# A change to a kernel

A Trainium2 kernel in raw Bass. Each change is traced through the code before it is run; then its result is given, and at the end why.

## The inputs

From the reference program:

~~~python
D_MODEL = 1024
BATCH = 1
SEQ = 512
DEPTH = 2
NSA_HEADS = 8
NSA_KV_HEADS = 2
NSA_GROUP = NSA_HEADS // NSA_KV_HEADS
HEAD_DIM = 64
ROPE_DIMS = HEAD_DIM // 4
ROPE_THETA = 500000.0
CMP_BLOCK = 32
CMP_STRIDE = 16
CMP_HIDDEN = 2 * HEAD_DIM
SLC_BLOCK = 64
SLC_TOPK = 16
WINDOW = 512
Q_BLOCK = 128
SLC_Q_CHUNK = 32
NSA_WIDTH = NSA_HEADS * HEAD_DIM
KV_WIDTH = NSA_KV_HEADS * HEAD_DIM
S5_WIDTH = 256
S5_GROUP_CH = 16
S5_GROUPS = S5_WIDTH // S5_GROUP_CH
S5_STATE = 64
N_BRANCHES = 2
N_EXPERT_GROUPS = 4
EXPERTS_PER_GROUP = 8
N_EXPERTS = N_EXPERT_GROUPS * EXPERTS_PER_GROUP
EXPERT_TOP_K = 2
EXPERT_FF = 512
MOE_BLOCK = 128
RMS_EPS = 1e-6
NEG_BIG = -1e30
IN_COLS = NSA_WIDTH + 6 * KV_WIDTH + 3 * NSA_HEADS + S5_WIDTH + N_BRANCHES * D_MODEL
kernel_name = 'hybrid_nsa_s5_hiermoe_trunk'
~~~

The reference program's inputs, by name, type and shape:

~~~text
x: float32 [1, 512, 1024]
positions: int32 [1, 512]
norm_mix: float32 [2, 1024]
norm_ffn: float32 [2, 1024]
w_in: float32 [2, 1024, 3608]
q_gain: float32 [2, 64]
k_gain: float32 [2, 64]
cmp_k_pos: float32 [2, 32, 64]
cmp_k_w1: float32 [2, 2048, 128]
cmp_k_w2: float32 [2, 128, 64]
cmp_v_pos: float32 [2, 32, 64]
cmp_v_w1: float32 [2, 2048, 128]
cmp_v_w2: float32 [2, 128, 64]
s5_a_re: float32 [2, 16, 64]
s5_a_im: float32 [2, 16, 64]
s5_log_dt: float32 [2, 16]
s5_b_re: float32 [2, 16, 64, 16]
s5_b_im: float32 [2, 16, 64, 16]
s5_c_re: float32 [2, 16, 16, 64]
s5_c_im: float32 [2, 16, 16, 64]
s5_d: float32 [2, 256]
s5_glu: float32 [2, 256, 512]
proj_nsa: float32 [2, 512, 1024]
proj_s5: float32 [2, 256, 1024]
w_out: float32 [2, 1024, 1024]
router_group: float32 [2, 1024, 4]
router_group_bias: float32 [2, 4]
router_expert: float32 [2, 1024, 32]
router_expert_bias: float32 [2, 32]
expert_gate: float32 [2, 32, 1024, 512]
expert_up: float32 [2, 32, 1024, 512]
expert_down: float32 [2, 32, 512, 1024]
~~~

## The kernel

This version passes the check below. Parts that the changes do not touch are left out, as marked.

~~~python
from contextlib import ExitStack
import itertools
import numpy as np
import concourse.bass as bass
from concourse import mybir
F32 = mybir.dt.float32
I32 = mybir.dt.int32
BF16 = mybir.dt.bfloat16
ALU = mybir.AluOpType
ACT = mybir.ActivationFunctionType
AX = mybir.AxisListType
P = 128
D = 1024
S = 512
NT = S // P
KD = D // P
DEPTH = 2
HEADS = 8
KVH = 2
GRP = HEADS // KVH
DH = 64
HALF = 8
NCMP = 31
CSTR = 16
CBLK = 32
NST = 8
# ... lines 27 to 29 left out
CH = 2 * SCH
NE = 32
FF = 512
KF = FF // P
CAP = 64
# ... lines 35 to 48 left out
GATES = [0, 1, 2, 3, 8, 9, 10, 11, 12, 13, 14, 15, 4, 5, 6, 7]
CHUNKS = ([("w_in", C_Q, KD, CW), ("w_in", C_Q + CW, KD, CW), ("w_in", C_KS, KD, CW), ("w_in", C_U, KD, CW),
           ("w_in", C_KC, KD, CW)]
          + [("w_in", C_GA + CW * (g // 2), KD, CW) for g in GATES[::2]]
# ... lines 53 to 55 left out
RING_AT = [0, 1, 2] + [3, 3] + [(c + 2) % NRING for c in range(5, len(CHUNKS))]
# ... lines 57 to 66 left out
FILL = [("gate", i) for i in GATES[:12]] + [("z", m) for m in range(4)] + [("gate", i) for i in GATES[12:]]
FIDX = {g: i for i, g in enumerate(FILL)}
FLEN = [KD if g[0] == "gate" else 2 for g in FILL]
# ... lines 70 to 77 left out
NEAR = [(t, half) for t in range(4) for half in range(2)]
NEAR_BANK = [4, 0, 6, 2]
def fill_steps():
    at = list(itertools.accumulate(x for n in FILL_AT for x in (n, 1)))
    ends = [sum(FLEN[:i + 1]) - FILL_AHEAD for i in range(len(FILL))]
# ... lines 83 to 85 left out
def fills_ending(step):
    return [i for i in range(FILLED, len(FILL)) if FILL_STEP[i] == step]
# ... lines 88 to 90 left out
def head_cols(i):
    return slice((NCMP + 1) * i, (NCMP + 1) * (i + 1))
# ... lines 93 to 96 left out
def trunk(nc, a, out):
    with ExitStack() as ctx:
        def sb(name, shape, dt=F32):
            return ctx.enter_context(nc.sbuf_tensor(name, shape, dt))
        sems = {"mix": [], "exp": []}
        def sem(name, part="mix"):
            s = ctx.enter_context(nc.semaphore(name))
            if part:
                sems[part].append(s)
            return s
        x = sb("x", [P, NT, D])
        h = sb("h", [P, NT, D])
        hT = sb("hT", [P, KD, S])
        raw = h
        mergedT = hT
        spare_slot = sb("spare_slot", [P, KD * FF])
        KB = 256
        arena = sb("arena", [P, 130 * KB])
        decay = sb("decay", [P, NST])
        def view(at_kb, *shape):
            n = int(np.prod(shape))
            v = arena[:, int(at_kb * KB):int(at_kb * KB) + n]
            names = "abcd"[:len(shape)]
            if len(shape) == 1:
                return v
            return v.rearrange(f"p ({' '.join(names)}) -> p {' '.join(names)}", **dict(zip(names, shape)))
        slots = [spare_slot] + [view(k, KD * FF) for k in (114, 0, 16, 32, 48)] + [h.rearrange("p t d -> p (t d)")]
        slots += [view(k, KD * FF) for k in (64, 80)] + [hT.rearrange("p k s -> p (k s)")]
        NSLOT = len(slots)
        BODY = 8
        LOADS = 6 * BODY
        KINDS = ("gate", "up", "down")
        def uses(s):
            return len(range(s, LOADS, NSLOT))
        def last_load(s):
            return s + NSLOT * (uses(s) - 1)
        def slot_of(i):
# ... lines 134 to 139 stand in the diff
        xg = view(96, KD, 2 * CAP)
        xrow = view(100, D + NROOT)
        hid = view(104.25, FF)
        actT = view(106.25, KF, P)
        yslot = view(110, D)
        ytok = [slots[8 + t // 2].rearrange("p (t k d) -> p t k d", t=2, k=2)[:, t % 2] for t in (2, 3, 0, 1)]
        share = spare_slot[:, 0:NT * P].rearrange("p (t c) -> p t c", t=NT)
        share_b = spare_slot[:, NT * P:2 * NT * P].rearrange("p (t c) -> p t c", t=NT)
        diag = spare_slot[:, 3 * NT * P:3 * NT * P + 2 * P].rearrange("p (k c) -> p k c", k=2)
        shareT = spare_slot[:, 2 * NT * P:3 * NT * P].rearrange("p (t c) -> p t c", t=NT)
        ring = [view(8 * i, KD * CW) for i in range(NRING)]
        gates = view(32, 16, S)
        qT = view(64, GRP, S)
        kT = view(72, 2, S)
        w_last = view(64, KD, CW + 24)
        k2 = view(76, 2, KVH + 1, S // 2)
        w1 = view(82, 2, 16, P)
        prob = view(76, 2, GRP, S)
        pT = view(92, 4, S)
        oT = view(100, GRP, S)
        lb = view(100, 2, NST, S5L, CH)
        qn = [view(126 + 2 * t, 512) for t in range(2)] + [view(100 + 2 * t, 512) for t in range(2)]
        s5x = view(100, 2, NST, S5J)
        s5in = view(32, 2, NST, P)
        s5out = view(40, 2, NST, S5L, CH)
        s5w = [view(48 + 4 * i, NST, S5J) for i in range(4)]
        c_rows = view(108, 2, 2, DH)
        kcraw, kcn = (view(108 + i / 2, P) for i in range(2))
        vcs = view(126, 2, P)
        kcT = view(127, KVH, NCMP + 1)
# ... lines 170 to 196 left out
        before = h[:, 2, 0:P]
# ... lines 198 to 251 left out
        y_rows = nc.dram_tensor("y_rows", (2 * S, D), F32, kind="Internal").ap()
        cnt = sb("cnt", [P, 13])
        rounds = sb("rounds", [P, 2], I32)
        bank = ctx.enter_context(nc.psum_tensor("bank", [P, 8, 512], F32))
# ... lines 256 to 266 left out
        exp_chain = sem("exp_chain", "exp")
# ... lines 268 to 296 left out
        fill_done = sem("fill_done")
        fill_evac = sem("fill_evac")
# ... lines 299 to 316 left out
        merge_mm = sem("merge_mm")
# ... lines 318 to 325 left out
        xt_copied = sem("xt_copied")
        member_ready = sem("member_ready")
        slots_ready = sem("slots_ready")
        table_mm = sem("table_mm")
        table_ready = sem("table_ready", "exp")
        shares_ready = sem("shares_ready", "exp")
        shares_turned = sem("shares_turned", "exp")
        shares_copied = sem("shares_copied", "exp")
        y_blank = sem("y_blank", "exp")
        y_near = sem("y_near", "exp")
        diag_ready = sem("diag_ready", "exp")
        r_exp_in = sem("r_exp_in")
        r_exp = sem("r_exp")
        prefix_mm = sem("prefix_mm")
        rounds_ready = sem("rounds_ready", "exp")
        slot_in = [sem(f"slot_in{i}", "exp") for i in range(NSLOT)]
        gate_free = sem("gate_free", "exp")
        up_free = sem("up_free", "exp")
        down_free = sem("down_free", "exp")
        x_out = sem("x_out", "exp")
        slot_copied = sem("slot_copied", "exp")
        row_copied = sem("row_copied", "exp")
        yslot_free = sem("yslot_free", "exp")
        rows_in = sem("rows_in", "exp")
        xt_done = sem("xt_done", "exp")
        xg_ready = sem("xg_ready", "exp")
        silu_done = sem("silu_done", "exp")
        act_ready = sem("act_ready", "exp")
        at_done = sem("at_done", "exp")
        at_ready = sem("at_ready", "exp")
        y_ready = sem("y_ready", "exp")
        y_out = sem("y_out", "exp")
        half_done = sem("half_done", "exp")
        comb_step = sem("comb_step", "exp")
        y_tok = [sem(f"y_tok{i}", "exp") for i in range(NT)]
        act_chain = sem("act_chain")
        dve_chain = sem("dve_chain")
        N_POOL = 21
        N_IDENT = 9
        EMPTY = 4096
        N_ROUTE_IN = 16 * 6
        N_MIX_IN = 16 * (4 + 2 + 2 + 1)
        N_DVE_CONST = 5
        def last_use(c):
            if c < 3:
                return pj_done, GIDX[("tok", c + 2, NT - 1)] + 1
            if c < 5:
                return pj_done, GIDX[[("u", 1), ("vc", 0)][c - 3]] + 1
            if c < 13:
                return fill_done, FIDX[("gate", GATES[2 * (c - 5) + 1])] + 1
            return merge_mm, KD // 2 if c == 14 else KD
        class Chain:
            def __init__(self, eng, s):
                self.eng, self.s, self.n = eng, s, 0
            def __call__(self, ins):
                ins.then_inc(self.s, 1)
                self.n += 1
                return self.n
            def sync(self, n=None):
                self.eng.wait_ge(self.s, self.n if n is None else n)
            def do(self, ins):
                self(ins)
                self.sync()
        def wait_reg(eng, s, value):
            eng.wait_ge(s, value)
            eng.sem_inc(tick, 1)
# ... lines 392 to 404 left out
        def _(pool):
# ... lines 406 to 409 left out
            step(pool.iota(half_i, [[SCH, 2]], base=0, channel_multiplier=1))
# ... lines 411 to 415 left out
            step(pool.iota(row_i, [[2 * P, NT], [1, 2]], base=-EMPTY, channel_multiplier=2))
            step(pool.iota(iota_i, [[32, 4], [1, 8], [8, 4]], base=0, channel_multiplier=0))
            pool.wait_ge(pool_const, n[0])
            step(pool.affine_select(out=ident[:, :], in_=ident[:, :], compare_op=ALU.not_equal, fill=1.0,
                                    base=0, pattern=[[-1, P]], channel_multiplier=1))
            step(pool.affine_select(out=causal[:, :], in_=causal[:, :], compare_op=ALU.is_ge, fill=BIG,
                                    base=0, pattern=[[-1, P]], channel_multiplier=1))
            step(pool.affine_select(out=before[:, :], in_=before[:, :], compare_op=ALU.is_gt, fill=0.0,
                                    base=0, pattern=[[1, P]], channel_multiplier=-1))
            step(pool.affine_select(out=cmpmask[:, :, :], in_=cmpmask[:, :, :], compare_op=ALU.is_ge, fill=BIG,
                                    base=-(CBLK - 1), pattern=[[P, NT], [-CSTR, NCMP + 1]], channel_multiplier=1))
            step(pool.affine_select(out=some[:, :], in_=some[:, :], compare_op=ALU.is_ge, fill=0.0,
                                    base=-(CBLK - 1), pattern=[[0, 1]], channel_multiplier=1))
# ... lines 429 to 440 left out
            with pool.Fori(0, DEPTH) as l:
# ... lines 442 to 488 left out
                for s in sems["exp"]:
# ... lines 490 to 492 left out
        def _(sp):
            sp.dma_start(x[:, 0, :], a["x"][0][0:P, :]).then_inc(x_tile[0], 16)
            with sp.Fori(0, DEPTH) as l:
                def small(s, dst, src):
                    sp.dma_start(dst, src, allow_slow_non_contiguous=True).then_inc(s, 16)
                def weights(c):
                    name, col, k, n = CHUNKS[c]
                    if chunk_before(c) is not None:
                        sp.wait_ge(*last_use(chunk_before(c)))
                    dst = ring[RING_AT[c]].rearrange("p (k n) -> p k n", k=k)
                    if name == "proj_nsa":
                        src = lay(name, l)[:, col:col + n].rearrange("(j g d) n -> j d g n", j=KVH, g=GRP)
                        for j in range(KVH):
                            for g in range(GRP):
                                sp.dma_start(dst[DH * j:DH * j + DH, g, :], src[j, :, g, :]).then_inc(ring_in[RING_AT[c]], 16)
                    else:
                        src = lay(name, l)[:, col:col + n].rearrange("(k p) n -> p k n", p=P)
                        sp.dma_start(dst, src).then_inc(ring_in[RING_AT[c]], 16)
                enter(sp, mix_clear, l)
# ... lines 512 to 515 left out
                wait_reg(sp, pe_left, l + 1)
                sp.dma_start(w_last, lay("w_in", l)[:, C_KS + CW:C_KS + 2 * CW + 24].rearrange("(k p) n -> p k n", p=P))\
# ... lines 518 to 523 left out
                for i, name in enumerate(("s5_b_re", "s5_b_im")):
                    small(s5_in, sbm[:, i, :, :], lay(name, l).rearrange("(t g) n c -> (g n) t c", g=2))
                for i, name in enumerate(("s5_c_re", "s5_c_im")):
                    small(s5_in, c_rows[:, i, :, :], lay(name, l).rearrange("(k g) c n -> k (g c) n", k=2).rearrange("k p n -> p k n"))
                small(s5_in, sd[0:CH, :], lay("s5_d", l).rearrange("(t c) -> c t", c=CH))
                small(head_in, q_gain[:, :], lay("q_gain", l).partition_broadcast(P))
                small(head_in, k_gain[:, :], lay("k_gain", l).partition_broadcast(P))
                weights(3)
                weights(4)
                for i, c in enumerate("kv"):
                    for m in range(0, CSTR, 8):
                        small(mix_in, w1[:, i, m:m + 8, :],
                              lay(f"cmp_{c}_w1", l).rearrange("(m p) n -> p m n", p=P)[:, m:m + 8, :])
                    small(mix_in, cpos[:, i, :], lay(f"cmp_{c}_pos", l).rearrange("(m e) d -> (e d) m", e=2))
                    small(mix_in, w2[:, i, :], lay(f"cmp_{c}_w2", l))
                small(route_in, g_ffn[:, :], lay("norm_ffn", l).rearrange("(p k) -> p k", p=P))
                small(route_in, w_r[:, :, 0:4], lay("router_group", l).rearrange("(k p) n -> p k n", p=P))
                small(route_in, w_r[:, :, 4:NR], lay("router_expert", l).rearrange("(k p) n -> p k n", p=P))
                small(route_in, b_r[:, 0:4], lay("router_group_bias", l).partition_broadcast(P))
                small(route_in, b_r[:, 4:NR], lay("router_expert_bias", l).partition_broadcast(P))
                small(route_in, g_route[:, :], lay("norm_ffn", l).rearrange("(k p) -> p k", p=P))
                small(mix_in, w_glu, lay("s5_glu", l).rearrange("(k p) n -> p k n", p=P))
                enter(sp, exp_clear, l)
                rows = y_rows.rearrange("(s k) d -> s k d", k=2)
                for k in range(2):
                    sp.dma_start(rows[:, k, :], a["x"][0]).then_inc(y_blank, 16)
                for c in range(5, len(CHUNKS)):
                    weights(c)
                def load(i, pair, last=False):
                    w = a["expert_" + KINDS[i % 6 // 2]]
# ... lines 554 to 560 stand in the diff
                    d.then_inc(slot_in[i % LOADS % NSLOT], 16)
                def freed(i):
                    return {"gate": gate_free, "up": up_free}[KINDS[i % 6 // 2]]
                sp.wait_ge(o_evac, 8)
                for c in range(2):
                    cols = slice(512 * c, 512 * c + 512)
                    sp.dma_start(w_o[:, c], lay("w_out", l)[:, cols].rearrange("(k p) n -> p k n", p=P))\
                      .then_inc(w_o_in[c], 16)
                sp.wait_ge(sT_ready, 2)
                for i in range(2):
                    load(i, 0)
                sp.wait_ge(merged, KD)
                for i in range(2, 7):
                    load(i, i // 6)
                sp.wait_ge(out_mm, 2 * NT - 1)
                load(7, 1)
                sp.wait_ge(out_mm, 2 * NT)
                leave(sp, left_mix)
                sp.wait_ge(x_out, 32 * NT)
                load(8, 1)
                sp.wait_ge(rows_in, 16)
                load(9, 1)
                sp.wait_ge(rounds_ready, 1)
                nb = sp.value_load(rounds[0:1, 0:1], min_val=1, max_val=MAXR)
                earlier = sp.value_load(rounds[0:1, 1:2], min_val=0, max_val=PAIRS * (MAXR - 1))
                def refill(j, base, pair, last=False):
                    i = j % LOADS
                    prev = last_load(i) if j >= LOADS else j - NSLOT
                    if KINDS[prev % 6 // 2] == "down":
                        wait_reg(sp, down_free, base + (prev // 6 + 1))
                    else:
                        done = prev % 2 + 1 if by_halves(prev, last) else 2
                        wait_reg(sp, freed(prev), base * 2 + (prev // 6 * 2 + done))
                    load(i, pair, last)
                with sp.Fori(0, nb * (PAIRS // BODY) - 1) as q:
                    for j in range(NSLOT, LOADS + NSLOT):
                        refill(j, q * BODY, (q * BODY + j // 6) % PAIRS)
                for j in range(NSLOT, LOADS):
                    refill(j, earlier + (PAIRS - BODY), PAIRS - BODY + j // 6, True)
                wait_reg(sp, up_free, earlier * 2 + 2 * (PAIRS - 1))
                wait_reg(sp, y_out, earlier * 16 + 16 * (PAIRS - 1))
                for t in range(NT):
                    sp.dma_start(ytok[t], y_rows[2 * P * t:2 * P * t + 2 * P, :].rearrange("(p k) d -> p k d", k=2))\
                      .then_inc(y_tok[t], 16)
                wait_reg(sp, gate_free, earlier * 2 + 2 * PAIRS)
                leave(sp, left_exp)
            for t in range(NT):
                sp.wait_ge(x_tile[t], 16 * (DEPTH + 1))
                sp.dma_start(out[0][P * t:P * t + P, :], x[:, t, :]).then_inc(out_sem, 16)
            sp.wait_ge(out_sem, 16 * NT)
# ... lines 611 to 614 left out
        def _(pe):
# ... lines 616 to 628 left out
            def mm(dst, pairs, tap=None):
                for i, (w, m) in enumerate(pairs):
                    r = pe.matmul(dst, w, m, start=(i == 0), stop=(i == len(pairs) - 1))
                    if tap is not None and i >= len(pairs) - 4:
# ... lines 633 to 635 left out
            def fill(n):
                for left in range(n, 0, -1):
                    i, k = filled
                    if i == len(FILL):
                        return
                    kind, m = FILL[i]
                    if k == 0 and i:
                        pe.wait_ge(fill_evac, i)
                    if kind == "gate":
                        w = chunk(5 + GATES.index(m) // 2)
# ... lines 646 to 649 left out
                    last = k == FLEN[i] - 1
                    r = pe.matmul(bank[:, FB, :], lhs, rhs, start=(k == 0), stop=last)
                    if last:
                        r.then_inc(fill_done, 1)
                    filled[:] = [i + 1, 0] if last else [i, k + 1]
                return 0
            def group(g, tap=None):
# ... lines 657 to 666 left out
                elif kind in ("kc", "vc"):
# ... lines 668 to 670 left out
                elif kind == "tok" and g[1] == 5:
                    pe.wait_ge(last_in, 16)
                    r = mm(b[:, 0:CW + 24], [(hT[:, k, P * g[2]:P * g[2] + P], w_last[:, k, :]) for k in range(KD)])
                elif kind == "tok":
                    w = chunk(g[1] - 2)
                    r = mm(b[:, 0:CW], [(hT[:, k, P * g[2]:P * g[2] + P], w[:, k, :]) for k in range(KD)], tap)
                elif kind == "hid":
# ... lines 678 to 692 left out
                elif kind == "cmp":
# ... lines 694 to 703 left out
                elif kind == "tq":
# ... lines 705 to 708 left out
                elif kind == "tk":
# ... lines 710 to 713 left out
                elif kind == "tkc":
# ... lines 715 to 717 left out
            def s5_step(g):
# ... lines 719 to 726 left out
                elif kind == "s5l":
# ... lines 728 to 735 left out
                elif kind == "s5k":
# ... lines 737 to 745 left out
                elif kind == "s5v":
# ... lines 747 to 756 left out
                else:
                    pe.wait_ge(states_ready, 2)
                    for k, i in [(s // S5L, s % S5L) for s in range(g[1], g[2])]:
                        cols = slice(S5J * i, S5J * i + S5J)
                        for part in range(3):
                            for j in range(4):
                                t = 4 * k + j
                                w = toep[:, t, i, :] if part == 0 else s5out[:, part - 1, t, i, :]
                                m = us5[:, t, :] if part == 0 else s5x[:, part - 1, t, :]
                                r = pe.matmul(bank[CH * j:CH * j + CH, S5B + k, cols], w, m,
                                              start=(part == 0), stop=(part == 2))
                            if i == S5L - 1 and part == 2:
                                r.then_inc(y_done, 1)
                            if part < 2 or i % 2 == 0:
                                fill(1)
            def scores(n):
# ... lines 773 to 784 left out
                for i in range(4):
                    g, j = 2 * gp + i // 2, i % 2
                    pe.wait_ge(exp_done, 4 * n if UNITS[n - 1][2] == CMPB and i == 0 else 4 * (n - 1) + i + 1)
                    rows = slice(DH * j, DH * j + DH)
                    pe.matmul(bank[:, i, 0:nk], qT[rows, g, P * qt:P * qt + P], keys[rows, :], start=True, stop=False)
# ... lines 790 to 873 left out
            def prefix(t):
                pe.wait_ge(member_ready, t + 1)
                dst = bank[:, 6 + t % 2, 64:64 + NE]
                for i in range(t):
                    pe.matmul(dst, ones_h[:, :], member[:, i, :], start=(i == 0), stop=False)
                r = pe.matmul(dst, before_h[:, :], member[:, t, :], start=(t == 0), stop=True)
# ... lines 880 to 903 left out
                        logits(t - 1, 1)
                    out_part(t, 0, 6, KD)
                    out_part(t, 1, 0, 3)
                    if t:
                        prefix(t - 1)
                    if t == NT - 1:
                        out_part(t, 1, 3, 5)
                        turn_x(t, 0)
                        out_part(t, 1, 5, KD - 1)
                        logits(t, 0)
                        out_part(t, 1, KD - 1, KD)
                    else:
                        out_part(t, 1, 3, KD)
                    if t:
                        tabulate(t - 1)
                t = NT - 1
                turn_x(t, 1)
                logits(t, 1)
                keep_at_work(KEEP[0])
                prefix(t)
                keep_at_work(KEEP[1])
                tabulate(t)
                keep_at_work(KEEP[2])
            def experts(l):
                def turn_rows():
                    for k in range(KD):
                        r = pe.transpose(bank[:, k // 4, P * (k % 4):P * (k % 4) + P],
                                         xrow[:, k:D:KD], ident[:, :])
                        if k % 4 == 3:
                            r.then_inc(xt_done, 1)
# ... lines 934 to 941 stand in the diff
                            w = slot_of(first + e)[:, k, cols] if half is None else half_of(first + half)[:, e, k % (n // 2), cols]
                            r = pe.matmul(dst[CAP * e:CAP * e + CAP, :], moving[:, k, CAP * e:CAP * e + CAP], w,
                                          start=(k == 0), stop=(k == n - 1))
# ... lines 945 to 962 stand in the diff
                    if last:
                        pe.wait_ge(shares_ready, 1)
                        for t in range(NT):
                            r = pe.transpose(bank[:, 7, P * t:P * t + P], share[:, t, :], ident[:, :])
                        r.then_inc(shares_turned, 1)
                        keep_turning(1)
                    else:
                        wait_reg(pe, rows_in, it * 16 + 32)
                        turn_rows()
                    wait_reg(pe, act_ready, it + 1)
                    for f in range(KF):
                        r = pe.transpose(bank[:, 6, P * f:P * f + P], hid[:, f:FF:KF], ident[:, :])
                    r.then_inc(at_done, 1)
# ... lines 976 to 988 stand in the diff
                turn_rows()
                pe.wait_ge(rounds_ready, 1)
                nb = pe.value_load(rounds[0:1, 0:1], min_val=1, max_val=MAXR)
                earlier = pe.value_load(rounds[0:1, 1:2], min_val=0, max_val=PAIRS * (MAXR - 1))
                with pe.Fori(0, nb * (PAIRS // BODY) - 1) as q:
                    for pp in range(BODY):
                        pair(pp, q * BODY, False)
                for pp in range(BODY):
                    pair(pp, earlier + (PAIRS - BODY), pp == BODY - 1)
                pe.wait_ge(shares_copied, 1)
                for t, half in NEAR:
                    by_products = l == DEPTH - 1 and t == NT - 1
                    if t == 0:
                        wait_reg(pe, y_ready, earlier * 2 + (2 * PAIRS + 1 + half))
                    r = pe.matmul(bank[:, NEAR_BANK[t] + half, :], shareT[:, t, :], yslot[:, 512 * half:512 * half + 512],
                                  start=True, stop=not by_products)
                    if by_products:
                        pe.wait_ge(y_tok[t], 16)
                        pe.wait_ge(diag_ready, 2)
                        for k in range(2):
                            r = pe.matmul(bank[:, NEAR_BANK[t] + half, :], diag[:, k, :],
                                          ytok[t][:, k, 512 * half:512 * half + 512], start=False, stop=(k == 1))
                    r.then_inc(y_near, 1)
                    if l + 1 < DEPTH and (t, half) == NEAR[-2]:
                        enter(pe, mix_clear, l + 1)
                        turn(0)
            pe.wait_ge(pool_const, N_IDENT)
            pe.wait_ge(dve_const, 1)
            for i in range(4):
# ... lines 1018 to 1021 left out
            for l in range(DEPTH):
# ... lines 1023 to 1038 left out
                group(("u", 1))
                s5_step(("s5c", 0))
                for c in range(2, 6):
                    group(("tok", c, 2))
                group(("kc", 0))
                s5_step(("s5l", 0))
                group(("vc", 0), tap=0)
                group(("tok", 2, 3), tap=4)
                for c in range(3, 6):
                    group(("tok", c, 3))
                s5_step(("s5v", 0))
                for t in range(NT):
                    group(("tq", t))
                    group(("tk", t))
                    fill(1)
                group(("hid", 0))
                s5_step(("s5y", 0, 1))
                group(("cmp", 0))
                group(("cmp", 1))
                s5_step(("s5y", 1, S5L))
                group(("tkc", 0))
                s5_step(("s5y", S5L, 2 * S5L))
                assert filled == [FILLED, FILL_AHEAD % KD]
                pe.wait_ge(pj_evac, len(GROUPS))
                pe.wait_ge(gelu_done, 1)
                scores(0)
                for n in range(len(UNITS)):
                    fill(FILL_AT[n])
                    if n + 1 < len(UNITS):
# ... lines 1068 to 1074 stand in the diff
                leave(pe, left_mix)
                enter(pe, exp_clear, l)
                experts(l)
                leave(pe, left_exp)
                pe.sem_inc(pe_left, 1)
        @block.scalar
        def _(act):
            def square(l, t):
                act.wait_ge(x_tile[t], 16 * (l + 1))
                if t:
                    act.wait_ge(norm["mix", "sums"], t)
                act.activation(squares, x[:, t, :], ACT.Square, accum_out=stat[:, 0, t:t + 1])\
                   .then_inc(norm["mix", "sums"], 1)
            def root(t):
                act.wait_ge(norm["mix", "mean"], t + 1)
                act.activation(stat[:, 2, t:t + 1], stat[:, 1, t:t + 1], ACT.Sqrt).then_inc(norm["mix", "root"], 1)
            def ffn_square(t, c):
                act.wait_ge(x_mixed, 2 * t + c + 1)
                act.activation(junk, x[:, t, 512 * c:512 * c + 512], ACT.Square, accum_out=halves[:, c, t:t + 1])\
                   .then_inc(norm["ffn", "sums"], 1)
            def ffn_norm(t):
                ffn_square(t, 0)
                for c in range(2 if t < NT - 1 else 1):
                    act.wait_ge(xt_turned, 2 * t + c + 1)
                    if t >= 2:
                        act.wait_ge(logit_mm, t - 1)
                    act.activation(xT[:, t % 2, 4 * c:4 * c + 4, :].rearrange("p k t -> p (k t)"), bank[:, 4 + c, :], ACT.Copy)\
                       .then_inc(xt_copied, 1)
                act.wait_ge(norm["ffn", "sums"], 2 * t + 1)
                ffn_square(t, 1)
# ... lines 1105 to 1109 left out
            def evac(g):
# ... lines 1111 to 1119 left out
                elif kind in ("kc", "vc"):
                    o = 1 if kind == "vc" else 0
                    for hh in range(KVH):
                        rows = slice(DH * hh, DH * hh + DH)
                        for e in range(2):
                            r = act.activation(k2[DH * e:DH * e + DH, o, hh, :], b[rows, e:S:2], ACT.Copy)
                elif kind == "tok":
# ... lines 1127 to 1129 left out
                elif kind == "hid":
# ... lines 1131 to 1134 left out
                elif kind == "cmp":
# ... lines 1136 to 1142 left out
                elif kind == "tq":
                    r = act.activation(qT[:, :, P * g[1]:P * g[1] + P], b.rearrange("p (g t) -> p g t", g=GRP), ACT.Copy,
                                       scale=-SCALE)
                elif kind == "tk":
                    r = act.activation(kT[:, :, P * g[1]:P * g[1] + P],
                                       b[:, 0:2 * P].rearrange("p (g t) -> p g t", g=2), ACT.Copy)
                elif kind == "tkc":
                    for hh in range(KVH):
                        rows = slice(DH * hh, DH * hh + DH)
                        r = act.activation(kcT[rows, hh, 0:NCMP], b[rows, 0:NCMP], ACT.Copy)
                r.then_inc(pj_evac, 1)
            def qk_roots(t):
                cols = slice(16 * t, 16 * t + 16) if t < NT else slice(64, 66)
                act.wait_ge(qk_mean, t + 1)
                act.activation(qstat[:, 2, cols], qstat[:, 1, cols], ACT.Sqrt).then_inc(qk_root, 1)
            def evac_fill(i):
                act.wait_ge(fill_done, i + 1)
                kind, m = FILL[i]
                if kind == "gate":
                    r = act.activation(gates[:, m, :], bank[:, FB, :], ACT.Tanh, scale=0.5)
                elif m < 2:
# ... lines 1164 to 1166 left out
                r.then_inc(fill_evac, 1)
# ... lines 1168 to 1175 left out
            def exp(n, i):
# ... lines 1177 to 1209 left out
            for l in range(DEPTH):
# ... lines 1211 to 1266 left out
                for i in range(4):
                    exp(0, i)
                for n in range(len(UNITS)):
# ... lines 1270 to 1274 left out
                    for i in range(4):
                        if n + 1 < len(UNITS):
                            exp(n + 1, i)
# ... lines 1278 to 1295 left out
                with act.Fori(0, nb * PAIRS) as it:
# ... lines 1297 to 1299 left out
                    act.activation(actT.rearrange("p a b -> p (a b)"), bank[:, 6, :], ACT.Copy).then_inc(at_ready, 1)
# ... lines 1301 to 1307 left out
        def _(dve):
# ... lines 1309 to 1315 left out
            def reduce_angle(link, src, k, sin_in, cos_in, last):
                link.do(TS(k, src, 1.0 / TWO_PI, ROUND, ALU.mult, ALU.add))
                link.do(TS(k, k, ROUND, None, ALU.subtract))
                link.do(STT(sin_in, k, -PI_1, src, ALU.mult, ALU.add))
# ... lines 1320 to 1324 left out
                TS(cos_in, cos_in, PI_MAX, -PI_MAX, ALU.min, ALU.max).then_inc(last, 1)
                TS(sin_in, sin_in, PI_MAX, -PI_MAX, ALU.min, ALU.max).then_inc(last, 1)
# ... lines 1327 to 1350 left out
            def scale_tile(t):
                col = slice(t, t + 1)
# ... lines 1353 to 1365 left out
            for l in range(DEPTH):
# ... lines 1367 to 1403 left out
                for i, op in ((0, ALU.subtract), (1, ALU.add)):
                    for g in range(2):
                        rows = slice(DH * g, DH * g + DH)
                        link(TT(bbw[rows, i, :, SCH * g:SCH * g + SCH], bbt[rows, 2 * i, :, :], bbt[rows, 2 * i + 1, :, :], op))
# ... lines 1408 to 1440 left out
                def sums_qk(t):
                    if t < NT:
                        rows, cols, width, src = slice(0, P), slice(16 * t, 16 * t + 16), D, raw[:, t, :]
                        dve.wait_ge(pj_evac, GIDX[("tok", 5, t)] + 1)
                    else:
                        rows, cols, width, src = slice(0, NCMP), slice(64, 66), P, kcraw[0:NCMP, :]
                        dve.wait_ge(pj_evac, GIDX[("cmp", 0)] + 1)
                    do(TT(sq[rows, 0:width], src, src, ALU.mult))
                    do(dve.tensor_reduce(qstat[rows, 0, cols], sq[rows, 0:width].rearrange("p (n d) -> p n d", d=DH),
                                         AX.X, ALU.add))
                    TS(qstat[:, 1, cols], qstat[:, 0, cols], 1.0 / DH, EPS, ALU.mult, ALU.add).then_inc(qk_mean, 1)
                    dve.wait_ge(qk_root, t + 1)
                    do(dve.reciprocal(qstat[:, 0, cols], qstat[:, 2, cols]))
                def turned(x, rows, col, slot):
                    n = int(np.prod(x.shape[1:-1]))
                    x1, x2 = x[..., 0:HALF], x[..., HALF:2 * HALF]
                    tab = [y[rows, col, :] for y in (cost, sint)]
# ... lines 1458 to 1460 left out
                    tmp = [rtmp[rows, i, slot:slot + n, :] for i in range(4)]
# ... lines 1462 to 1464 left out
                def rope(parts, rows, col):
                    parts = [turned(x, rows, col, slot) for x, slot in parts]
                    for x1, x2, c, s, tmp in parts:
# ... lines 1468 to 1470 left out
                    for x1, x2, c, s, tmp in parts:
# ... lines 1472 to 1474 left out
                def norm_qk(t):
# ... lines 1476 to 1486 left out
                    rope([(Q, 0), (K, 8)], slice(0, P), t)
# ... lines 1488 to 1523 left out
                def place_taps():
                    dve.wait_ge(taps_done, 1)
                    for i in range(S5L):
                        for b in range(i, S5L):
                            d = b - i
                            dst = toep[CH * (S5L - 1 - i):CH * (S5L - i), :, b, :]
                            src = bank[CH * d:CH * d + CH, S5B, 0:NST * CH].rearrange("p (t c) -> p t c", t=NST)
                            r = TT(dst, src, dmat[0:CH], ALU.add) if d == 0 else dve.tensor_copy(dst, src)
                            r.then_inc(taps_ready, 1)
                def double(k, src):
                    link(TT(v(T1), ts(src), ts(src), ALU.mult))
                    do(STT(ts(k), tc(src), 2.0, ts(src), ALU.mult, ALU.mult))
# ... lines 1536 to 1585 left out
                rope([(K3, 0)], slice(0, NCMP), NT)
# ... lines 1587 to 1589 left out
                def gate_s5():
                    dve.wait_ge(fill_evac, FIDX[("z", 3)] + 1)
# ... lines 1592 to 1609 left out
                    s = rscale[:, n % 2, :]
                    dve.wait_ge(exp_done, 4 * n + 4)
                    do(dve.reciprocal(s, rsum[:, n % 2, :]))
                    gv = gsig[:, qt, :].rearrange("p (j g b) -> p g j b", j=KVH, g=GRP)[:, 2 * gp:2 * gp + 2, :, br]
                    do(TT(s.rearrange("p (g j) -> p g j", g=2), s.rearrange("p (g j) -> p g j", g=2), gv, ALU.mult))
                    if br == CMPB and qt == 0:
                        do(TS(s, s, some[:, 0:1], None, ALU.mult))
                    if br == CMPB:
                        pr = prob[:, n % 2, 0, 0:P].rearrange("p (i c) -> p i c", i=4)
                        TT(pr, pr, bc(s, NCMP + 1), ALU.mult).then_inc(p_ready, 4)
                        return
                    for i in range(4):
                        pr = prob[:, n % 2, i, 0:nk]
                        TS(pr, pr, s[:, i:i + 1], None, ALU.mult).then_inc(p_ready, 1)
                def evac_prob(n, kt):
                    c = first_tr(n) + kt
                    dve.wait_ge(tr_done, c + 1)
                    if c >= 4:
                        dve.wait_ge(pv_done, c - 3)
                    dve.tensor_copy(pT[:, c % 4, :], bank[:, 5, :]).then_inc(evac_dve, 1)
                for i in range(4):
                    maximum(0, i)
                for n in range(len(UNITS)):
                    weigh(n)
                    for i in range(4):
                        if n + 1 < len(UNITS):
                            maximum(n + 1, i)
                        if i % 2 and key_tiles(UNITS[n]) > i:
                            evac_prob(n, i)
                    if n == GATE_S5_AT:
                        gate_s5()
                for m in range(KD):
                    dve.wait_ge(merge_mm, m + 1)
                    o = 2 * (m % 2)
                    link(STT(gates[:, m, :], gates[:, m, :], 1.0, bank[:, o, :], ALU.add, ALU.mult))
                    do(STT(gates[:, 8 + m, :], gates[:, 8 + m, :], 1.0, bank[:, o + 1, :], ALU.add, ALU.mult))
                    TT(mergedT[:, m, :], gates[:, m, :], gates[:, 8 + m, :], ALU.add).then_inc(merged, 1)
                V = lambda i: rs[:, i, :]
                FIRST, RANK, ROUND_, PAIR, B_, A_, H64, T0_, T1_ = range(9)
                def mix_in_x(t, c):
                    dve.wait_ge(out_mm, 2 * t + c + 1)
                    xv = x[:, t, 512 * c:512 * c + 512]
                    STT(xv, bank[:, c, :], 0.5, xv, ALU.mult, ALU.add).then_inc(x_mixed, 1)
                def rstd(t):
                    dve.wait_ge(norm["ffn", "sums"], 2 * t + 2)
                    do(TT(stat[:, 1, t:t + 1], halves[:, 0, t:t + 1], halves[:, 1, t:t + 1], ALU.add))
                    TS(stat[:, 1, t:t + 1], stat[:, 1, t:t + 1], 1.0 / D, EPS, ALU.mult, ALU.add).then_inc(norm["ffn", "mean"], 1)
                    dve.wait_ge(norm["ffn", "root"], t + 1)
                    dve.reciprocal(row_root[:, t, :], stat[:, 2, t:t + 1].broadcast_to([P, NROOT])).then_inc(norm["ffn", "rstd"], 1)
                    dve.wait_ge(norm["ffn", "rstd"], t + 1)
                def choose(t):
                    L = lg[:, t, :]
                    g4 = lambda ap: ap.rearrange("p (g e) -> p g e", g=4)
                    dve.wait_ge(logit_mm, t + 1)
                    do(STT(L, bank[:, 6 + t % 2, 0:NR], row_root[:, t, 0:1], b_r[:, :], ALU.mult, ALU.add))
                    def first_max(src, n, top, first):
                        do(dve.tensor_reduce(top, src, AX.X, ALU.max))
                        do(STT(rt[:, 4, 0:n], src, top, desc[:, 0:n], ALU.is_equal, ALU.mult))
                        do(dve.tensor_reduce(first, rt[:, 4, 0:n], AX.X, ALU.max))
                    first_max(L[:, 0:4], 4, rs[:, 0, t:t + 1], rs[:, 1, t:t + 1])
                    do(TS(rt[:, 0, 0:4], desc[:, 0:4], rs[:, 1, t:t + 1], 1.0, ALU.is_equal, ALU.subtract))
                    do(STT(g4(rt[:, 1, :]), bc(rt[:, 0, 0:4], 8), BIG, g4(L[:, 4:NR]), ALU.mult, ALU.add))
                    tops, first = rt[:, 6, 0:8], [place[:, FIRST, t, k:k + 1] for k in range(2)]
                    do(dve.max(tops, rt[:, 1, :]))
                    for k in range(2):
                        n = link(STT(rt[:, 4 + k, :], rt[:, 1, :], tops[:, k:k + 1], desc[:, :], ALU.is_equal, ALU.mult))
                    link(dve.tensor_copy(rs[:, 2:4, t], tops[:, 0:2]))
                    link.sync(n)
                    do(dve.tensor_reduce(first[0], rt[:, 4, :], AX.X, ALU.max))
                    n = link(STT(rt[:, 5, :], desc[:, :], first[0], rt[:, 5, :], ALU.not_equal, ALU.mult))
                    link(TS(rt[:, 2, :], desc[:, :], first[0], None, ALU.is_equal))
                    link.sync(n)
                    do(dve.tensor_reduce(first[1], rt[:, 5, :], AX.X, ALU.max))
                    do(TS(rt[:, 3, :], desc[:, :], first[1], None, ALU.is_equal))
# ... lines 1684 to 1765 left out
                def gain_rows(q):
                    TT(xg[:, 4 * q:4 * q + 4, :], bank[:, q, :].rearrange("p (k c) -> p k c", k=4),
# ... lines 1768 to 1787 left out
                for t in range(NT):
                    for k, dst in enumerate((share, share_b)):
                        late(TS(dst[:, t, :], iota_f[:, :], place[:, B_, t, k:k + 1], w_near[:, t, k:k + 1],
# ... lines 1791 to 1797 left out
                def add_far(t, *ks):
                    for k in ks or range(2):
# ... lines 1800 to 1863 left out
~~~

## The check

Each version is built for the chip and then run in the instruction-level simulator with its race detector on. The run must end, and the outputs must be finite and agree with the reference within bounds. A version can fail by a data race, a semaphore race, a deadlock, NaN or inf, wrong values, a read of memory that it has not written, or a refusal by the build. The simulator fills memory that was never written with NaN and refuses most reads of bytes that still belong to an earlier tile.

## Change 1, to the kernel above

~~~diff
--- before.py
+++ after.py
@@ -134,6 +134,8 @@
             return slots[i % LOADS % NSLOT].rearrange("p (k n) -> p k n", k=KF if KINDS[i % 6 // 2] == "down" else KD)
         def by_halves(i, last):
             return i < 2 or (last and i >= LOADS - 4)
+        def by_quarters(i, last):
+            return last and i in (LOADS - 3, LOADS - 1)
         def half_of(i):
             return slot_of(i).rearrange("p (e k) n -> p e k n", e=2)
         squares = view(100, D)
@@ -554,7 +556,11 @@
                     if by_halves(i % LOADS, last):
                         n = KD * FF // 2
                         src = w[bass.ds(l * NE + 2 * pair, 2), :, :].rearrange("o (p k) n -> p o (k n)", p=P)
-                        d = sp.dma_start(half_of(i).rearrange("p e k n -> p e (k n)"), src[:, :, n * (i % 2):n * (i % 2) + n])
+                        dst, src = half_of(i).rearrange("p e k n -> p e (k n)"), src[:, :, n * (i % 2):n * (i % 2) + n]
+                        if by_quarters(i % LOADS, last):
+                            sp.dma_start(dst[:, :, 0:n // 2], src[:, :, 0:n // 2]).then_inc(slot_in[i % LOADS % NSLOT], 16)
+                            dst, src = dst[:, :, n // 2:n], src[:, :, n // 2:n]
+                        d = sp.dma_start(dst, src)
                     else:
                         src = w[bass.ds(l * NE + 2 * pair + i % 2, 1), :, :]
                         d = sp.dma_start(slot_of(i), src.rearrange("o (p k) n -> p (o k) n", p=P))
@@ -934,8 +940,8 @@
                 def keep_turning(n):
                     for i in range(n):
                         pe.matmul(bank[:, i % 2, 0:CW], ident[:, :], w_r.rearrange("p k n -> p (k n)")[:, 0:CW], start=True, stop=True)
-                def both(dst, moving, first, cols, n, half=None, second_half=None):
-                    for k in range(n) if half is None else range(n // 2 * half, n // 2 * half + n // 2):
+                def both(dst, moving, first, cols, ks, n, half=None, second_half=None):
+                    for k in ks:
                         if k == n // 2 and second_half is not None:
                             wait_reg(pe, xg_ready, second_half)
                         for e in range(2):
@@ -945,18 +951,23 @@
                     return r
                 def pair(pp, base, last):
                     it = base + pp
-                    def landed(*loads):
+                    def landed(*loads, part=0):
                         for i in loads:
                             s = i % NSLOT
-                            wait_reg(pe, slot_in[s], base * (16 * uses(s) // BODY) + 16 * (i // NSLOT + 1))
+                            wait_reg(pe, slot_in[s], base * (16 * uses(s) // BODY) + 16 * (i // NSLOT + 1 + part))
                     def matrix(dst, first, free, second_half=None):
                         if by_halves(first, last):
                             for half in range(2):
-                                landed(first + half)
-                                both(dst, xg, first, slice(0, FF), KD, half, second_half).then_inc(free, 1)
+                                parts = 2 if by_quarters(first + half, last) else 1
+                                for part in range(parts):
+                                    landed(first + half, part=part)
+                                    n = KD // 2 // parts
+                                    k = KD // 2 * half + n * part
+                                    r = both(dst, xg, first, slice(0, FF), range(k, k + n), KD, half, second_half)
+                                r.then_inc(free, 1)
                         else:
                             landed(first, first + 1)
-                            both(dst, xg, first, slice(0, FF), KD, None, second_half).then_inc(free, 2)
+                            both(dst, xg, first, slice(0, FF), range(KD), KD, None, second_half).then_inc(free, 2)
                     wait_reg(pe, xg_ready, it * 3 + 2)
                     matrix(bank[:, 2, :], 6 * pp, gate_free, it * 3 + 4)
                     matrix(bank[:, 3, :], 6 * pp + 2, up_free)
@@ -976,13 +987,17 @@
                     if last:
                         keep_turning(3)
                     wait_reg(pe, at_ready, it + 1)
-                    for rows in range(2) if last else (None,):
-                        landed(*((6 * pp + 4, 6 * pp + 5) if rows is None else (6 * pp + 4 + rows,)))
+                    steps = [(0, range(0, 2)), (1, range(2, 3)), (1, range(3, 4))] if last else [(None, range(KF))]
+                    for rows, ks in steps:
+                        if rows is None:
+                            landed(6 * pp + 4, 6 * pp + 5)
+                        else:
+                            landed(6 * pp + 4 + rows, part=max(ks[0] - 2, 0))
                         for half in range(2):
-                            if rows != 1:
+                            if ks[0] == 0:
                                 wait_reg(pe, y_ready, it * 2 + (1 + half))
-                            r = both(bank[:, 4 + half, :], actT, 6 * pp + 4, slice(512 * half, 512 * half + 512), KF, rows)
-                            if half == 0 and rows != 0:
+                            r = both(bank[:, 4 + half, :], actT, 6 * pp + 4, slice(512 * half, 512 * half + 512), ks, KF, rows)
+                            if half == 0 and ks[-1] == KF - 1:
                                 r.then_inc(half_done, 1)
                     r.then_inc(down_free, 1)
                 pe.wait_ge(rows_in, 16)
@@ -1068,7 +1083,6 @@
                         scores(n + 1)
                     values(n)
                 fill(FLEN[0] * len(FILL))
-                pe.wait_ge(fill_evac, len(FILL))
                 pe.wait_ge(sT_ready, 2)
                 merge()
                 project_out_and_route()
~~~

### Trace

1. Inventory, in diff order.
   - Helpers: `by_quarters` is true only with `last` and load 45 or 47.
   - SP `load`: those loads become two `dma_start` calls, each adding 16 to `slot_in[i % LOADS % NSLOT]`.
   - PE `both`: takes an explicit `ks`.
   - PE `landed`/`matrix`: a `part` term in the slot wait, and quarter loops into banks 2 and 3.
   - PE down product: three steps over `actT`, banks 4 and 5, `y_ready`, `half_done`, `down_free`.
   - PE tail of attention: `pe.wait_ge(fill_evac, len(FILL))` is removed before the merge.

2. Helper values. `NSLOT` is 1 + 5 + 1 + 2 + 1 = 10, and `LOADS` is 48. Load 45 is the second half of "up" in slot 5; load 47 is the second half of "down" in slot 7. Both satisfy `i >= LOADS - 4`, so the new branch sits inside the `by_halves` branch. The first preloads pass `last=False`, so they never split.

3. Do the slices cover each half exactly? `n = KD * FF // 2` = 8 * 512 / 2 = 2048. `half_of(i)` rearranged is [128, 2, 2048]. The first DMA fills 0:1024 for both experts, the second 1024:2048. For "up" a row of k is 512 wide, so the parts are k = 4,5 and k = 6,7. For "down" a row is 1024 wide, so the parts are k = 2 and k = 3. The source is sliced from column 2048 first, then the same way. The right-hand side of the tuple assignment uses the old `src`. The bytes are complete and disjoint.

4. Does `both` consume the same k values? In `matrix` for first = 44: half 0 has one part, n = 4, k = 0..3. Half 1 has two parts, n = 2, with ranges 4,5 and 6,7. The weight index `k % (n // 2)` inside `both` uses its own n = 8, giving 0,1 then 2,3. `start=(k == 0)` and `stop=(k == n - 1)` still fall on 0 and 7. `r.then_inc(free, 1)` fires once per half, so `up_free` gains 2 as before. The unsplit call passes `range(KD), KD, None, second_half`, with every argument in place. These operands raise nothing.

5. The down steps. For the last pair: rows 0 with k 0,1; rows 1 with k 2; rows 1 with k 3. `y_ready` is waited for both halves at `ks[0] == 0`. `half_done` is raised once, where `ks[-1] == 3`, after bank 4 ends. `down_free` follows the last bank 5 product. For an ordinary pair, `range(KF)` satisfies both tests, which matches the old behaviour. The accumulation groups in banks 4 and 5 start once each, and nothing clears their bits between steps.

6. Semaphore totals in the last pass. `uses(5)` covers 5, 15, 25, 35, 45, which is 5, so the base factor is 16 * 5 / 8 = 10. With base B, load 35 brings slot 5 to 10B + 64. Part 0 waits for 10B + 16 * (4 + 1) = 10B + 80; part 1 waits for 10B + 96. The two new DMAs bring the semaphore to 10B + 96. Slot 7 has uses 7, 17, 27, 37, 47 and the same numbers. No later printed load reuses either slot before the clear in `sems["exp"]`, so the additional 16 is not carried into a later wait. The counts are reachable and no hang follows.

7. Does 10B + 80 identify the first quarter? SP executes:
   `sp.dma_start(dst[:, :, 0:n // 2], ...).then_inc(slot_in[...], 16)`
   and then directly `d = sp.dma_start(dst, src)` with `d.then_inc(slot_in[...], 16)`. No SP wait lies between them. PE waits for the intermediate total while both may be in flight. The Trainium skill's page "DMA: Bandwidth & Descriptors" says a DMA's 16 is made of increments from engines that finish independently, and that two DMAs in flight on one semaphore can fill each other's count. Example: 10 increments of quarter A plus 6 of quarter B reach 10B + 80 while 6 engines of A are unfinished. PE would then read k = 4,5 of "up" too early.

8. Might the shared SP queue close this? The same page states that completion is not FIFO per issuing engine. Shape does not help: a destination of 128 partitions uses all 16 engines, and none has to finish A on behalf of the others. In the old code, load 45 was one DMA, preceded in slot 5 by load 35. `refill` waited for load 35's use to be freed, and PE had by then waited for its complete total. The old intermediate totals were therefore unambiguous. The new wait at part 0 can be met by either DMA's increments, and nothing printed orders them. Load 47 repeats this at `down`.

9. Does the total at part 1 repair it? At 10B + 96 all 32 increments are present, so k = 6,7 are safe. The matmuls for k = 4,5 have been issued before that, so it closes nothing for them.

10. The removed wait. PE fills wait `fill_evac >= i` before fill i starts. With 12 + 4 + 4 = 20 fills, PE has observed 19 before fill 19, gate 7. The removed line was the printed one that covered its evacuation. DVE reads `gates[:, 7, :]` after `merge_mm` 8. Does another line order the ACT Tanh before that? `o_evac` or `sT_ready` may, but their increments, the start of `merge()` and the value of `FB` lie in left-out lines. `gate_s5` waits only through z3, that is 16. This stays a possible race that the printed lines cannot settle.

11. Weighing. Slices, argument order, counts and accumulation flags hold. The removed wait is undecided, though it would be met earlier if it failed. The finding shown by printed lines is the intermediate wait on `slot_in[5]`, repeated on `slot_in[7]`. Two unordered DMAs feed one count that PE tests halfway. That is a semaphore race first, with the early weight read as its consequence. The forecast is a failure of the semaphore kind.

Verdict before the run: it fails with a semaphore race (chance of passing: 13 in 100).

### Result

The version failed with a data race.

~~~text
RaceCondition: Single-core race (core 0)
READ(arena) without proper synchronization with prior op WRITE(arena) which is Activation instruction #266, but this READ is only synchronized with Activation instructions through #265.
Prior Instruction I-8847 : ACT Activation wait:S[fill_done]>=20 out=[dt.float32@arena_set+11776:[[33280, 128], [1, 512]]] in=[dt.float32@bank_set+3584:[[4096, 128], [1, 512]], 0, 0.5, 0] func=ActivationFunctionType.Tanh  update:S[fill_evac]++1
Current Instruction I-10604 : DVE TensorScalarPtr wait:S[merge_mm]>=8 out=[dt.float32@arena_set+11776:[[33280, 128], [1, 512]]] in=[dt.float32@arena_set+11776:[[33280, 128], [1, 512]], 1, dt.float32@bank_set+1024:[[4096, 128], [1, 512]]] op0=AluOpType.add reverse0=False op1=AluOpType.mult reverse1=False apply_transpose=False is_tensor_scalar_addr=False is_scalar_tensor_tensor=True is_tensor_tensor_scan=False negate_second_output=False  update:S[dve_chain]++1
~~~

## Trying a fix

Step 10 named it: I-8847 is the Tanh of fill 19, waiting `fill_done` 20 and writing `gates[:, 7, :]` at offset 11776; I-10604 reads it after `merge_mm` 8. The deleted `fill_evac` wait returns. The separate slip in steps 7 and 8 gets `quarter_in`.

~~~diff
--- before.py
+++ after.py
@@ -342,4 +342,5 @@
         rounds_ready = sem("rounds_ready", "exp")
         slot_in = [sem(f"slot_in{i}", "exp") for i in range(NSLOT)]
+        quarter_in = {i: sem(f"quarter_in{i}", "exp") for i in (LOADS - 3, LOADS - 1)}
         gate_free = sem("gate_free", "exp")
         up_free = sem("up_free", "exp")
@@ -559,5 +560,5 @@
                         dst, src = half_of(i).rearrange("p e k n -> p e (k n)"), src[:, :, n * (i % 2):n * (i % 2) + n]
                         if by_quarters(i % LOADS, last):
-                            sp.dma_start(dst[:, :, 0:n // 2], src[:, :, 0:n // 2]).then_inc(slot_in[i % LOADS % NSLOT], 16)
+                            sp.dma_start(dst[:, :, 0:n // 2], src[:, :, 0:n // 2]).then_inc(quarter_in[i % LOADS], 16)
                             dst, src = dst[:, :, n // 2:n], src[:, :, n // 2:n]
                         d = sp.dma_start(dst, src)
@@ -955,5 +956,8 @@
                         for i in loads:
                             s = i % NSLOT
-                            wait_reg(pe, slot_in[s], base * (16 * uses(s) // BODY) + 16 * (i // NSLOT + 1 + part))
+                            if part == 0 and by_quarters(i, last):
+                                pe.wait_ge(quarter_in[i], 16)
+                            else:
+                                wait_reg(pe, slot_in[s], base * (16 * uses(s) // BODY) + 16 * (i // NSLOT + 1))
                     def matrix(dst, first, free, second_half=None):
                         if by_halves(first, last):
@@ -1084,4 +1088,5 @@
                     values(n)
                 fill(FLEN[0] * len(FILL))
+                pe.wait_ge(fill_evac, len(FILL))
                 pe.wait_ge(sT_ready, 2)
                 merge()
~~~

PE again waits for all 20 evacuations before the merge, so `merge_mm` 8 carries the Tanh to DVE. Each first quarter has its own semaphore with exactly 16 increments, and `slot_in` returns to 10B + 80 for the second. Both new semaphores are cleared with `sems["exp"]` after PE has waited for them. The risks are two more semaphores and a clearing or counting rule in left-out lines, which seem small. Chance of passing: 88 in 100.

The patched version passed the check.

The run confirms that the two repairs pass together; no run tested the returned wait or the `quarter_in` lines alone, and the patched version was not run on a chip. The returned wait cures the race but takes back that line of the change; the split into quarters stays. A DVE wait for `fill_evac` 20 before m = 7 would also order this read. That the two semaphores are cleared is a guess: the body of `for s in sems["exp"]:` is left out.

## Why change 1 failed

The rule that decides is that engines synchronize only through semaphores, as the Trainium skill's big-picture page says. PE's wait before the last fill asks for 19 evacuations, so it covers gate 6 and not gate 7. Before the change, the PE wait for all 20 preceded `merge()`, so every `merge_mm` increment carried the order to DVE. On a chip nothing holds DVE back for the Tanh, so stale or half-written gates are possible. The eight merge groups come before the read and may hide the fault (not run).

The trace in hindsight. Step 10 reached the place and then left the case as undecided, since `o_evac` or `sT_ready` might order the Tanh. The failing run shows that neither did. On DVE, `for m in range(KD):` waits, of other engines' counts, only for `merge_mm`, and `fill(FLEN[0] * len(FILL))` issues whatever fills remain just before the merge. The removed line was the only printed wait for 20 on `fill_evac`.

Step 11 ranked the `slot_in` wait first, although it noted that the merge comes earlier. The arithmetic in steps 6 and 7 holds. That second fault is real by the rule on two DMAs that share a semaphore: the second quarter's increments are ordered neither after the wait nor after the increments that it counted. No run reported it, because the first failure came before `experts(l)`; the patched version removes it. The verdict's semaphore race was therefore not the failure of this run, which was a data race on `arena`.

To carry over. When a wait is deleted, compare the highest count still waited for with the count that the later accesses need, and follow each producer no longer covered to its first reader or overwriter, also on a third engine that had the order only through the waiting one. The deletion is safe where another chain of waits still carries that order. Rank that against later faults by where the kernel meets it.
